# A change to a kernel

A Trainium2 kernel in Tile. Each change is traced through the code before it is run; then its result is given, and at the end why.

## The inputs

From the reference program:

~~~python
D_MODEL = 1024
BATCH = 1
SEQ = 256
DEPTH = 2
N_META = 16
BLOCK = 128
N_A_LAYERS = DEPTH // 2
N_B_LAYERS = DEPTH - N_A_LAYERS
CONV_WIDTH = 31
N_HEADS = 8
HEAD_DIM = D_MODEL // (2 * N_HEADS)
V_DIM = 2 * HEAD_DIM
ROT_DIM = HEAD_DIM // 4
ROPE_THETA = 500000.0
PEER_HEADS = 8
PEER_KEYS = 128
PEER_EXPERTS = PEER_KEYS * PEER_KEYS
PEER_HALF = 128
PEER_QDIM = 2 * PEER_HALF
PEER_TOPK = 16
PEER_CHUNK = 128
EPS = 1e-6
kernel_name = "yoco_conformer_diffattn_peer"
_drawn_inputs = setup_inputs
def setup_inputs(seed: int = 0) -> dict:
    key = jax.random.key(seed)
    ks = jax.random.split(key, 32)
    D = D_MODEL
    nrm = lambda k, shape, scale: jax.random.normal(k, shape, jnp.float32) * scale
    gain = lambda k, shape: 1.0 + 0.01 * jax.random.normal(k, shape, jnp.float32)
    return {
        "x": nrm(ks[0], (BATCH, SEQ, D), 1.0),
        "meta_tokens": nrm(ks[1], (N_META, D), 1.0),
        "a_norm_g": gain(ks[2], (N_A_LAYERS, D)),
        "a_pw1_w": nrm(ks[3], (N_A_LAYERS, D, 2 * D), D ** -0.5),
        "a_pw1_b": nrm(ks[4], (N_A_LAYERS, 2 * D), 0.01),
        "a_dw_w": nrm(ks[5], (N_A_LAYERS, CONV_WIDTH, D), CONV_WIDTH ** -0.5),
        "a_dw_b": nrm(ks[6], (N_A_LAYERS, D), 0.01),
        "a_ln_g": gain(ks[7], (N_A_LAYERS, D)),
        "a_ln_b": nrm(ks[8], (N_A_LAYERS, D), 0.01),
        "a_pw2_w": nrm(ks[9], (N_A_LAYERS, D, D), D ** -0.5),
        "a_pw2_b": nrm(ks[10], (N_A_LAYERS, D), 0.01),
        "kv_norm_g": gain(ks[11], (D,)),
        "w_kv": nrm(ks[12], (D, 2 * N_HEADS * HEAD_DIM + N_HEADS * V_DIM), D ** -0.5),
        "b_norm_g": gain(ks[13], (N_B_LAYERS, D)),
        "b_wq": nrm(ks[14], (N_B_LAYERS, D, 2 * N_HEADS * HEAD_DIM), D ** -0.5),
        "b_lambda_q1": nrm(ks[15], (N_B_LAYERS, HEAD_DIM), 0.1),
        "b_lambda_k1": nrm(ks[16], (N_B_LAYERS, HEAD_DIM), 0.1),
        "b_lambda_q2": nrm(ks[17], (N_B_LAYERS, HEAD_DIM), 0.1),
        "b_lambda_k2": nrm(ks[18], (N_B_LAYERS, HEAD_DIM), 0.1),
        "b_subln_g": gain(ks[19], (N_B_LAYERS, V_DIM)),
        "b_wo": nrm(ks[20], (N_B_LAYERS, N_HEADS * V_DIM, D), D ** -0.5),
        "f_norm_g": gain(ks[21], (DEPTH, D)),
        "f_wq": nrm(ks[22], (DEPTH, D, PEER_HEADS * PEER_QDIM), D ** -0.5),
        "f_subkey1": nrm(ks[23], (DEPTH, PEER_KEYS, PEER_HALF), PEER_HALF ** -0.5),
        "f_subkey2": nrm(ks[24], (DEPTH, PEER_KEYS, PEER_HALF), PEER_HALF ** -0.5),
        "f_u": nrm(ks[25], (DEPTH, PEER_EXPERTS, D), D ** -0.5),
        "f_v": nrm(ks[26], (DEPTH, PEER_EXPERTS, D), D ** -0.5),
        "final_norm_g": gain(ks[27], (D,)),
    }
def setup_inputs(seed=0):
    import zlib
    import numpy as np
    out = dict(_drawn_inputs(seed))
    spreads = {}
    factors = {'a_norm_g': 8.0,
     'a_pw1_b': 5.938,
     'a_dw_b': 2.875,
     'a_ln_g': 6.556,
     'a_ln_b': 6.433,
     'a_pw2_b': 3.569,
     'kv_norm_g': 8.0,
     'b_norm_g': 8.0,
     'b_lambda_k2': 4.131,
     'b_subln_g': 8.0,
     'f_norm_g': 8.0,
     'f_wq': 3.056,
     'f_subkey1': 3.121,
     'f_subkey2': 3.115,
     'f_u': 3.423,
     'f_v': 3.048,
     'final_norm_g': 6.238}
    for name, (base, spread) in spreads.items():
        noise = np.random.default_rng([zlib.crc32(name.encode()), seed]).standard_normal(out[name].shape)
        drawn = base * np.exp(spread * noise) if base else spread * noise
        out[name] = __import__('jax').numpy.asarray(drawn.astype(out[name].dtype))
    for name, factor in factors.items():
        out[name] = (out[name] * factor).astype(out[name].dtype)
    return out
~~~

## The kernel

This version passes the check below. Parts that the changes do not touch are left out, as marked.

~~~python
import math
from contextlib import ExitStack
import numpy as np
import concourse.bass as bass
import concourse.tile as tile
from concourse import mybir
F32 = mybir.dt.float32
F32R = mybir.dt.float32r
I32 = mybir.dt.int32
U32 = mybir.dt.uint32
AF = mybir.ActivationFunctionType
ALU = mybir.AluOpType
AX = mybir.AxisListType
P = 128
D = 1024
ND = D // P
M = 16
N = 256
T = M + N
CW = 31
# ... lines 21 to 23 left out
VECS = ["a_norm", "dw_b", "ln_g", "ln_b", "pw2_b", "kv_norm", "b_norm", "f_norm0", "f_norm1",
        "pw1_ba", "pw1_bg"]
VI = {n: i for i, n in enumerate(VECS)}
C_IDENT, C_IOTA, C_FOLD = 0, 128, 256
# ... lines 28 to 41 stand in the diff
    c = np.zeros((P, CW_TOT), np.float32)
    c[:, C_IDENT:C_IDENT + P] = np.eye(P, dtype=np.float32)
    c[:, C_IOTA:C_IOTA + P] = np.arange(P, dtype=np.float32)[None]
    for p in range(P):
# ... lines 46 to 52 left out
    ct = np.ones((P, T), np.float32)
    st = np.zeros((P, T), np.float32)
    for comp in range(2):
        for half in range(2):
            b = comp * 64 + half * 8
            ct[b:b + 8] = cos.T
# ... lines 59 to 66 stand in the diff
    V, S, PE, SY, GP = nc.vector, nc.scalar, nc.tensor, nc.sync, nc.gpsimd
    PSUM = bass.MemoryType.PSUM
    root = ExitStack()
    def pool(st, name, bufs, side="left", space=None):
        kw = dict(name=name, bufs=bufs)
        if space is not None:
            kw["space"] = space
        else:
            kw["side"] = side
# ... lines 76 to 82 stand in the diff
    rawp = pool(stc, "raw", 3, "right")
    hlp = pool(stc, "hl", 5, "right")
    hT = cp.tile([P, ND, T], F32, name="hT")
    vec = cp.tile([P, len(VECS), ND], F32, name="vec")
# ... lines 87 to 93 left out
    ident = cst[:, C_IDENT:C_IDENT + P]
    iota = cst[:, C_IOTA:C_IOTA + P]
    fold = cst[:, C_FOLD:C_FOLD + M]
    def vcol(name, dt):
        return vec[:, VI[name], dt:dt + 1]
    def bank():
        return psp.tile([P, 512], F32, name="mm", bufs=4)
    def half_pair():
        return [psp.tile([P, 512], F32, name="acc", bufs=2) for _ in range(2)]
    H = ND // 2
# ... lines 104 to 106 left out
        def __init__(self, src, n, quick=False):
# ... lines 108 to 134 left out
        def fetch(self):
            if self.at < len(self.blocks):
                w = wpool.tile([P, ND, P], F32, name="w")
                SY.dma_start(out=w, in_=self.blocks[self.at])
                self.held.append(w)
                self.at += 1
# ... lines 141 to 153 left out
    def mm24(out, parts, xh, xl, c0, n, halves=(0, 1)):
# ... lines 155 to 161 left out
    def rsqrt(wk, ps_ap, n, scale, tag="", then=None):
# ... lines 163 to 165 left out
        V.tensor_scalar(out=v, in0=ps_ap, scalar1=scale, scalar2=EPS, op0=ALU.mult, op1=ALU.add)
        S.activation(s, v, AF.Sqrt)
        if then is not None:
            preload(then)
        V.reciprocal(out=r, in_=s)
        V.tensor_tensor(out=s, in0=r, in1=r, op=ALU.mult)
        V.scalar_tensor_tensor(out=s, in0=s, scalar=-0.5, in1=v, op0=ALU.mult, op1=ALU.mult)
# ... lines 173 to 192 stand in the diff
        return r
    def spread_rows(rt, chunks, n):
        tp = bank()
        for j, (c, w) in enumerate(chunks):
            PE.matmul(tp[:, c:c + w], lhsT=rt[0:w, j:j + 1].to_broadcast([w, P]), rhs=ident[0:w, 0:w],
                      start=True, stop=True)
        return tp[:, 0:n]
    def mm8(out, w, x, c0, n):
        for j in range(ND):
            PE.matmul(out, lhsT=w[:, j, :], rhs=x[:, j, c0:c0 + n], start=(j == 0), stop=(j == ND - 1))
    def split_x(src, hi, lo):
        S.activation(hi, src, AF.Copy)
        V.tensor_tensor(out=lo, in0=src, in1=hi.bitcast(F32), op=ALU.subtract)
    def gain_split(gname, xh, xl, c0, n):
        for d in range(ND):
            S.activation(xh[:, d, :], hT[:, d, c0:c0 + n], AF.Copy, scale=vcol(gname, d))
            V.scalar_tensor_tensor(out=xl[:, d, :], in0=hT[:, d, c0:c0 + n], scalar=vcol(gname, d),
                                   in1=xh[:, d, :].bitcast(F32), op0=ALU.mult, op1=ALU.subtract)
# ... lines 211 to 254 stand in the diff
        dw = lp.tile([P, ND, CW], F32, name="dw")
        SY.dma_start(out=dw, in_=a["dw"])
        xh = lp.tile([P, ND, T], F32R, name="xh")
        xl = lp.tile([P, ND, T], F32R, name="xl")
        gain_split("a_norm", xh, xl, 0, T)
# ... lines 260 to 266 stand in the diff
                rstd = up.tile([P, T], F32, name="rbc", bufs=1)
                S.activation(rstd, spread_rows(stat(sqs, ALL, "c", then=AF.Sigmoid), ALL, T), AF.Copy)
                box["r"] = rstd
            rstd = box["r"]
# ... lines 271 to 278 left out
            u = up.tile([P, CW - 1 + T], F32, name="u", bufs=LAG + 2)
            V.memset(u[:, 0:CW - 1], 0.0)
            V.tensor_tensor(out=u[:, CW - 1:], in0=acc[:, :T], in1=rstd, op=ALU.mult)
            V.scalar_tensor_tensor(out=u[:, CW - 1:], in0=u[:, CW - 1:], scalar=vcol("pw1_ba", i),
# ... lines 283 to 365 stand in the diff
        def constants():
            SY.dma_start(out=mask, in_=a["cst"][:, C_MASK:C_MASK + P])
# ... lines 368 to 382 stand in the diff
        def gained(gname, c0, n, x):
            for d in range(ND):
                S.activation(x[:, d, :], hT[:, d, c0:c0 + n], AF.Copy, scale=vcol(gname, d))
        def inputs(*widths):
            x = wk.tile([P, ND * T], F32, name="xin", bufs=1)
            r, c = [], 0
            for n in widths:
# ... lines 390 to 416 stand in the diff
            pu = wk.tile([P, M], U32, name="pu")
            scr = wk.tile([P, M * M], F32, name="scr2", bufs=1)
            top16(cand.rearrange("p a b -> p (a b)"), ts, pu, scr)
            return ts, pu
        def resolve(pu, idx, out):
            ru = wk.tile([P, 2, M], U32, name="ru")
            V.tensor_scalar(out=ru[:, 0], in0=pu, scalar1=4, scalar2=None, op0=ALU.logical_shift_right)
            V.tensor_scalar(out=ru[:, 1], in0=pu, scalar1=15, scalar2=None, op0=ALU.bitwise_and)
            rf = wk.tile([P, 2, M], F32, name="rf")
            V.tensor_copy(rf, ru)
            xf = wk.tile([P, 2, M], F32, name="xf")
            V.tensor_copy(xf, idx)
            oh = wk.tile([P, 2 * M, M], F32, name="oh", bufs=1)
            V.tensor_tensor(out=oh, in0=rf.rearrange("p a b -> p (a b)").unsqueeze(2).to_broadcast([P, 2 * M, M]),
                            in1=iota[:, 0:M].unsqueeze(1).to_broadcast([P, 2 * M, M]), op=ALU.is_equal)
            oh4 = oh.rearrange("p (h k) r -> p h k r", h=2)
            V.tensor_tensor(out=oh4, in0=oh4, in1=xf.unsqueeze(2).to_broadcast([P, 2, M, M]), op=ALU.mult)
            ev = wk.tile([P, 2, M], F32, name="ev")
            V.tensor_reduce(out=ev, in_=oh4, axis=AX.X, op=ALU.add)
            V.scalar_tensor_tensor(out=ev[:, 0], in0=ev[:, 0], scalar=128.0, in1=ev[:, 1], op0=ALU.mult, op1=ALU.add)
            V.tensor_copy(out, ev[:, 0])
        def gates(ts, rts, g):
            sm = wk.tile([P, 1], F32, name="sm")
            V.tensor_scalar(out=g, in0=ts, scalar1=ts[:, 0:1], scalar2=None, op0=ALU.subtract)
            S.activation(g, g, AF.Exp, scale=rts, accum_out=sm)
# ... lines 442 to 475 stand in the diff
            for half in range(2):
                mps = bank()
                for h in range(8):
                    PE.matmul(mps[:, 0:P], lhsT=zz[:, half, h, :], rhs=sk[:, 0, half, :],
                              start=(h == 0), stop=(h == 7))
                scr = wk.tile([P, P], F32, name="scr")
                top16(mps[:, 0:P], mvals[:, half], midx[:, half], scr)
                yield
            tv, pu = candidates(mvals[:, 0], mvals[:, 1])
# ... lines 485 to 488 left out
            chosen[0, 2, 0] = (meidx, mgate)
            yield
        class Phase:
            def __init__(self, layer, t, heads):
                self.layer, self.t, self.heads = layer, t, heads
# ... lines 494 to 502 stand in the diff
                    c0, n = cols(self.t)
                    for d in range(ND):
                        PE.matmul(self.acc[d // H][:, (d % H) * P:(d % H + 1) * P], lhsT=hT[:, d, c0:c0 + n],
                                  rhs=ident, start=(d % H == 0), stop=False, skip_group_check=True)
            def end(self):
                self.done = True
# ... lines 509 to 515 stand in the diff
                  (1, 0): Phase(1, 0, 8), (1, 1): Phase(1, 1, 8)}
        class Group:
            def __init__(self, layer, t, h):
                self.ph, self.h = phases[layer, t], h
# ... lines 520 to 534 stand in the diff
                S.activation(d, d, AF.Gelu, scale=self.ph.rt)
            def weigh(self, k):
# ... lines 537 to 543 stand in the diff
                    self.ph.sums()
                first = fresh and self.layer == 0
                last = k == M - 1 and self.h == self.ph.heads - 1
                out = self.ph.acc
# ... lines 548 to 552 left out
                    g = wk.tile([P, P], F32, name="dg", bufs=4)
                    S.activation(g, ident, AF.Copy, scale=w)
                for half in range(2):
                    PE.matmul(out[half], lhsT=g, rhs=r[:, half * 512:(half + 1) * 512], start=first, stop=last,
                              skip_group_check=self.layer == 1)
                if last:
                    self.ph.end()
        def wait(layer, t):
            while not phases[layer, t].done:
                yield True
        def fold_meta():
            mo = phases[0, 2].row
            tp = bank()
# ... lines 566 to 569 left out
        def fold_rows(t):
            c0, n = cols(t)
            row = phases[0, t].row
            for half in range(2):
                tp = bank()
                for j in range(H):
                    d = half * H + j
                    PE.transpose(tp[:, j * P:(j + 1) * P], row[:, d * P:(d + 1) * P], ident)
                h_ = hT[:, half * H:(half + 1) * H, c0:c0 + n]
                V.tensor_tensor(out=h_, in0=tp.rearrange("p (d m) -> p d m", d=H), in1=h_, op=ALU.add)
# ... lines 580 to 591 stand in the diff
            V.tensor_tensor(out=lpr, in0=lv[:, :, 0], in1=lv[:, :, 1], op=ALU.mult)
            lps = bank()
            PE.matmul(lps[:, 0:2], lhsT=one1[0:64, :].to_broadcast([64, P]), rhs=lpr, start=True, stop=True)
            S.activation(lam, lps[:, 0:2], AF.Exp)
            V.scalar_tensor_tensor(out=lam[:, 0:1], in0=lam[:, 0:1], scalar=LAM_INIT, in1=lam[:, 1:2],
                                   op0=ALU.add, op1=ALU.subtract)
            V.tensor_scalar(out=subg, in0=subg, scalar1=1.0 - LAM_INIT, scalar2=None, op0=ALU.mult)
        def attention(t):
# ... lines 600 to 606 stand in the diff
            rt = stat(squares(lambda d: hT[:, d, c0:c0 + n], n), chunks, "a%d" % t)
            yield
# ... lines 609 to 617 stand in the diff
            yield
            gained("b_norm", q0_, P, xb)
            yield
            if t == 0:
                box["kT"] = lp.tile([P, 8, T], F32, name="zk")
            kT = box["kT"]
            if t == 0:
# ... lines 625 to 632 stand in the diff
                for h in range(h0, h0 + m):
                    V.tensor_scalar(out=osb[:, h], in0=osb[:, h], scalar1=r[:, h - h0:h - h0 + 1], scalar2=None,
                                    op0=ALU.mult)
                    tp = bank()
# ... lines 637 to 640 left out
            for h in range(8):
                acc = bank()
                mm8(acc[:, :n], weights.get(), xk, 0, n)
                rotate(acc, n, rope[:, 0, c0:c0 + n], rope[:, 1, c0:c0 + n], kT[:, h, c0:c0 + n])
                yield
# ... lines 646 to 652 stand in the diff
                mx = wk.tile([P, 2], F32, name="mx")
                scs = []
                for c in range(2):
                    sc = bank()
                    PE.matmul(sc[:, 0:nk], lhsT=qT[c * 64:(c + 1) * 64, :], rhs=kT[c * 64:(c + 1) * 64, h, 0:nk],
                              start=True, stop=True)
                    scs.append(sc)
                for c in range(2):
                    sc = scs[c]
# ... lines 662 to 670 stand in the diff
                acc = bank()
                if t == 0:
                    mm8(acc[:, :n], w, xk, 0, n)
                    vt = wk.tile([P, n], F32, name="vt", bufs=1)
                    S.activation(vt, acc[:, :n], AF.Copy)
                    tp = bank()
# ... lines 677 to 691 left out
                at = wk.tile([P, 3, P], F32, name="at", bufs=1)
# ... lines 693 to 707 left out
            for b in range(ND):
                acc = bank()
# ... lines 710 to 712 left out
        def ready_layer1(t):
            c0, n = cols(t)
            ph = phases[1, t]
            rt = stat(squares(lambda d: hT[:, d, c0:c0 + n], n), [(0, P)], "f%d" % t)
            ph.rt = rt[:, 0:1]
            yield
# ... lines 719 to 725 stand in the diff
        def final(t):
# ... lines 727 to 740 stand in the diff
                                       op0=ALU.mult, op1=ALU.mult)
                SY.dma_start(out=out_ap[t * P:(t + 1) * P, k * 512:(k + 1) * 512], in_=y)
# ... lines 743 to 778 stand in the diff
            tp = bank()
# ... lines 780 to 786 stand in the diff
            lambdas()
            yield from wait(0, 0)
            yield from fold_rows(0)
            yield from wait(0, 2)
            fold_meta()
            yield
            yield from attention(0)
            yield from ready_layer1(0)
            yield from wait(0, 1)
# ... lines 796 to 802 stand in the diff
        order = [(0, 0, h) for h in range(8)]
        bg = background()
        order.insert(META_AT, (0, 2, 0))
        order += [(l, t, h) for l, t in ((0, 1), (1, 0), (1, 1)) for h in range(8)]
        credit, left, slots = 0.0, True, []
        total = M * len(order)
        for s in range(total + SUB + VLAG):
            if s < total:
                if s % M == 0:
                    key = order[s // M]
                    while key not in chosen:
                        assert not next(bg), key
                    cur = Group(*key)
                    if cur.ph.xps is None:
# ... lines 817 to 826 stand in the diff
                while left and credit >= 1.0:
                    credit -= 1.0
                    said = next(bg, 0)
# ... lines 830 to 838 left out
            if s % SUB == SUB - 1 and s < total:
                cur.gelu(s % M - SUB + 1)
        for _ in bg:
            pass
# ... lines 843 to 851 stand in the diff
def pcols(v):
    return v.reshape(-1, P).T
def pack_inputs(i):
    i = {k: np.asarray(v) for k, v in i.items()}
# ... lines 856 to 863 left out
    sk = np.stack([i["f_subkey1"], i["f_subkey2"]], axis=1).transpose(0, 3, 1, 2)
    r = {
# ... lines 866 to 870 left out
        "pw2": pack_blocks(i["a_pw2_w"][0]),
        "wkvq": np.stack([pack_blocks(wkv[:, :D]), pack_blocks(i["b_wq"][0]), pack_blocks(wkv[:, D:])],
                         axis=1).reshape(3 * ND, P, ND, P),
# ... lines 874 to 883 stand in the diff
        "subg": i["b_subln_g"][0].reshape(P, 1),
    }
    return {k: np.ascontiguousarray(v) for k, v in r.items()}
# ... lines 887 to 899 left out
~~~

## The check

Each version is built for the chip and then run in the instruction-level simulator with its race detector on. The run must end, and the outputs must be finite and agree with the reference within bounds. A version can fail by a data race, a semaphore race, a deadlock, NaN or inf, wrong values, a read of memory that it has not written, or a refusal by the build. The simulator fills memory that was never written with NaN and refuses most reads of bytes that still belong to an earlier tile. Tile gives a tile its slot at its first write; tiles of one tag take their slots in the order in which the code first writes them, while other ready work may be reordered; a deadlock over slots is found when the kernel is built.

## Change 1, to the kernel above

~~~diff
--- before.py
+++ after.py
@@ -28,14 +28,16 @@
 C_LOW = 272
 C_MASK = C_LOW
 C_ROPE = C_MASK + 128
-CW_TOT = C_ROPE + 4 * T
-PE_TAPS = 13
-LAG = 3
-NU = 9
-NV = 12
+CW_TOT = C_ROPE + 2 * T
+JOINT_TAPS = 14
+FIRST_TAPS = 16
+REST_TAPS = 12
+LATE = (5, 6, 7)
+LAG = 2
+NR = 10
 NW = 5
-VLAG = 2
-SUB = 4
+VLAG = 1
+SUB = 2
 META_AT = 8
 RATE = {(0, 0): 1.15, (0, 1): 1.1, (1, 0): 1.2, (1, 1): 0.3}
 def shape_consts():
@@ -59,8 +61,6 @@
             st[b:b + 8] = sin.T if half else -sin.T
     c[:, C_ROPE:C_ROPE + T] = ct
     c[:, C_ROPE + T:C_ROPE + 2 * T] = st
-    c[:, C_ROPE + 2 * T:C_ROPE + 3 * T] = ct * np.float32(0.125)
-    c[:, C_ROPE + 3 * T:C_ROPE + 4 * T] = st * np.float32(0.125)
     return c
 def build(tc, a, out_ap):
     nc = tc.nc
@@ -76,7 +76,7 @@
         return st.enter_context(tc.tile_pool(**kw))
     cp = pool(root, "consts", 1)
     wpool = pool(root, "w", NW)
-    vrp = pool(root, "vr", NV)
+    rp = pool(root, "rows", NR)
     keep = pool(root, "keep", 1)
     psp = pool(root, "pst", 1, space=PSUM)
     stc = ExitStack()
@@ -173,20 +173,20 @@
         V.scalar_tensor_tensor(out=r, in0=s, scalar=1.5, in1=r, op0=ALU.add, op1=ALU.mult)
         return r
     def pair(src, d, n):
-        s0 = keep.tile([P, T], F32, name="sa", bufs=4)[:, 0:n]
+        s0 = keep.tile([P, T], F32, name="sa", bufs=2)[:, 0:n]
         s1 = keep.tile([P, T], F32, name="sb", bufs=2)[:, 0:n]
         S.activation(s0, src(d), AF.Square)
         S.activation(s1, src(d + 1), AF.Square)
         V.tensor_tensor(out=s0, in0=s0, in1=s1, op=ALU.add)
         return s0
     def squares(src, n):
-        return [pair(src, d, n) for d in range(0, ND, 2)]
+        return (pair(src, d, n) for d in range(0, ND, 2))
     def stat(sq, chunks, tag, then=None):
         tp = bank()
         for i, x in enumerate(sq):
             for j, (c, w) in enumerate(chunks):
                 PE.matmul(tp[:, j:j + 1], lhsT=x[:, c:c + P], rhs=one1, start=(i == 0 and j == 0),
-                          stop=(i == len(sq) - 1), skip_group_check=True)
+                          stop=(i == H - 1), skip_group_check=True)
         n = len(chunks)
         r = keep.tile([P, n], F32, name="st" + tag)
         V.tensor_copy(r, rsqrt(keep, tp[:, 0:n], n, 1.0 / D, tag="n%d" % n, then=then))
@@ -211,44 +211,63 @@
     ALL = [(0, M), (M, P), (M + P, P)]
     PART = [(0, M + P, [(0, M), (M, P)]), (M + P, P, [(0, P)])]
     cc = keep.tile([P, 3 * D], F32, name="vcc")[:, 0:ND * T].rearrange("p (d t) -> p d t", d=ND)
-    ycat = keep.tile([P, ND * T], F32, name="oo")
     meanw = keep.tile([P, 1], F32, name="meanw")
     V.memset(meanw, 1.0 / D)
+    means = {}
+    def mean_part(i, c0, n):
+        if not means:
+            means["t"] = bank()
+        PE.matmul(means["t"][:, c0:c0 + n], lhsT=meanw.to_broadcast([P, P]), rhs=cc[:, i, c0:c0 + n],
+                  start=len(means) == 1, stop=i == ND - 1, skip_group_check=True)
+        means[i, c0] = True
     def layer_norm(part):
         c0, n, chunks = PART[part]
-        mean = bank()
-        for d in range(ND):
-            PE.matmul(mean[:, :n], lhsT=meanw.to_broadcast([P, P]), rhs=cc[:, d, c0:c0 + n], start=(d == 0),
-                      stop=(d == ND - 1))
-        yield
         def centred(d):
             x = cc[:, d, c0:c0 + n]
-            V.tensor_tensor(out=x, in0=x, in1=mean[:, :n], op=ALU.subtract)
+            V.tensor_tensor(out=x, in0=x, in1=means["t"][:, c0:c0 + n], op=ALU.subtract)
             return x
         sq = []
         for d in range(0, ND, 2):
             sq.append(pair(centred, d, n))
             yield
         rt = stat(sq, chunks, "ln%d" % part, then=AF.Silu)
+        yield
         rs = spread_rows(rt, chunks, n)
-        yield
-        y = ycat[:, ND * c0:ND * (c0 + n)].rearrange("p (d n) -> p d n", d=ND)
         for d in range(ND):
-            t = keep.tile([P, T], F32, name="sb", bufs=2)[:, 0:n]
-            V.tensor_tensor(out=t, in0=cc[:, d, c0:c0 + n], in1=rs, op=ALU.mult)
-            S.activation(y[:, d, :], t, AF.Silu, scale=vcol("ln_g", d), bias=vcol("ln_b", d))
-            yield
-        normed[part] = y
-    normed = {}
+            x = cc[:, d, c0:c0 + n]
+            V.tensor_tensor(out=x, in0=x, in1=rs, op=ALU.mult)
+            S.activation(x, x, AF.Silu, scale=vcol("ln_g", d), bias=vcol("ln_b", d))
+            if d % 4 == 3:
+                yield
     pw2 = []
-    def point(part):
+    def point(part, after=None):
         c0, n, _ = PART[part]
+        together = 3 if part == 0 else 0
+        accs = [bank() for _ in range(together)]
+        for d in range(ND if together else 0):
+            for b, acc in enumerate(accs):
+                PE.matmul(acc[:, :n], lhsT=pw2[b][:, d, :], rhs=cc[:, d, c0:c0 + n], start=(d == 0),
+                          stop=(d == ND - 1))
         for b in range(ND):
-            acc = bank()
-            mm8(acc[:, :n], pw2[b], normed[part], 0, n)
             h_ = hT[:, b, c0:c0 + n]
-            V.scalar_tensor_tensor(out=h_, in0=acc[:, :n], scalar=vcol("pw2_b", b), in1=h_, op0=ALU.add, op1=ALU.add)
-            yield
+            if b < together:
+                acc = accs[b]
+            else:
+                acc = bank()
+                if part:
+                    PE.matmul(acc[:, :n], lhsT=ident, rhs=h_, start=True, stop=False)
+                for d in range(ND):
+                    PE.matmul(acc[:, :n], lhsT=pw2[b][:, d, :], rhs=cc[:, d, c0:c0 + n],
+                              start=(d == 0 and not part), stop=(d == ND - 1))
+            if part:
+                S.activation(h_, acc[:, :n], AF.Identity, bias=vcol("pw2_b", b))
+            else:
+                V.scalar_tensor_tensor(out=h_, in0=acc[:, :n], scalar=vcol("pw2_b", b), in1=h_, op0=ALU.add,
+                                       op1=ALU.add)
+            if after is not None:
+                after(b)
+            yield
+    box = {}
     def conv():
         st = ExitStack()
         lp = pool(st, "cl", 1, "right")
@@ -260,7 +279,7 @@
         sqs = squares(lambda d: hT[:, d, :], T)
         up = pool(st, "cu", 3, "right")
         dg = pool(st, "cd", 4, "right")
-        held, us, box = {}, {}, {}
+        held, us = {}, {}
         def cb(b, acc):
             i = b // 2
             if b == 0:
@@ -283,83 +302,108 @@
                                    in1=held.pop(i), op0=ALU.add, op1=ALU.mult)
             us[i] = u
             if i >= LAG:
-                for _ in taps([i - LAG], 0, T):
-                    pass
-        diags = {}
-        def taps(tiles, c0, n, hold=False):
-            cps = {}
-            for i in tiles:
-                cps[i] = psp.tile([P, 512], F32, name="acc", bufs=2)
-                for k in range(PE_TAPS):
-                    if (i, k) in diags:
-                        g = diags.pop((i, k))
-                    else:
-                        g = dg.tile([P, P], F32, name="dk" if hold else "dg", bufs=2 * PE_TAPS if hold else 4)
-                        S.activation(g, ident, AF.Copy, scale=dw[:, i, k:k + 1])
-                        if hold:
-                            diags[i, k] = g
-                    PE.matmul(cps[i][:, :n], lhsT=g, rhs=us[i][:, c0 + k:c0 + k + n], start=(k == 0),
-                              stop=(k == PE_TAPS - 1))
-            for k in range(PE_TAPS, CW):
-                for i in tiles:
-                    y = cc[:, i, c0:c0 + n]
-                    x = us[i][:, c0 + k:c0 + k + n]
-                    if k == PE_TAPS:
-                        V.tensor_scalar(out=y, in0=x, scalar1=dw[:, i, k:k + 1], scalar2=vcol("dw_b", i),
-                                        op0=ALU.mult, op1=ALU.add)
-                    else:
-                        V.scalar_tensor_tensor(out=y, in0=x, scalar=dw[:, i, k:k + 1], in1=y,
-                                               op0=ALU.mult, op1=ALU.add)
-                    yield
-            for i in tiles:
-                y = cc[:, i, c0:c0 + n]
-                V.tensor_tensor(out=y, in0=cps[i][:, :n], in1=y, op=ALU.add)
-            yield
+                first_taps(i - LAG)
+        wide = {}
+        def build(i):
+            t = rp.tile([P, 2 * D], F32, name="row").rearrange("p (k c) -> p k c", k=FIRST_TAPS)
+            wide[i] = t
+            for k in range(FIRST_TAPS):
+                S.activation(t[:, k, :], ident, AF.Copy, scale=dw[:, i, k:k + 1])
+                yield
+        def first_taps(i):
+            late = i in LATE
+            n, m = (M + P, FIRST_TAPS) if late else (T, JOINT_TAPS)
+            cp = on_pe(i, 0, n, m)
+            for _ in on_dve(i, cp, 0, n, m):
+                pass
+            if i:
+                mean_part(i - 1, 0, M + P if i - 1 in LATE else T)
+        def on_pe(i, c0, n, m):
+            cp = psp.tile([P, 512], F32, name="acc", bufs=2)
+            for k in range(m):
+                if i in LATE:
+                    g = wide[i][:, k, :]
+                else:
+                    g = dg.tile([P, P], F32, name="dg")
+                    S.activation(g, ident, AF.Copy, scale=dw[:, i, k:k + 1])
+                PE.matmul(cp[:, :n], lhsT=g, rhs=us[i][:, c0 + k:c0 + k + n], start=(k == 0), stop=(k == m - 1))
+            return cp
+        def on_dve(i, cp, c0, n, m):
+            y = cc[:, i, c0:c0 + n]
+            for k in range(m, CW):
+                x = us[i][:, c0 + k:c0 + k + n]
+                if k == m:
+                    V.tensor_scalar(out=y, in0=x, scalar1=dw[:, i, k:k + 1], scalar2=vcol("dw_b", i),
+                                    op0=ALU.mult, op1=ALU.add)
+                else:
+                    V.scalar_tensor_tensor(out=y, in0=x, scalar=dw[:, i, k:k + 1], in1=y,
+                                           op0=ALU.mult, op1=ALU.add)
+                yield
+            V.tensor_tensor(out=y, in0=cp[:, :n], in1=y, op=ALU.add)
+            yield
+        def builds_():
+            for i in LATE:
+                yield from build(i)
+        builds = builds_()
+        next(builds)
         src = streams["pw1"]
         for b in range(src.n):
             parts = src.get()
             acc = bank()
             mm24(acc[:, :T], parts, xh, xl, 0, T)
             cb(b, acc)
+            if b >= 2:
+                for _ in range(4):
+                    next(builds, None)
             if b == 7:
                 for j in range(ND):
-                    w = vrp.tile([P, ND, P], F32, name="vrow")
+                    if j % 2 == 0:
+                        two = rp.tile([P, 2 * D], F32, name="row").rearrange("p (a d n) -> p a d n", a=2, d=ND)
+                    w = two[:, j % 2]
                     SY.dma_start(out=w, in_=a["pw2"][j])
                     pw2.append(w)
                 for _ in range(NW - 1):
                     weights.fetch()
-        for _ in taps([ND - LAG], 0, T):
-            pass
-        pair_ = [ND - 2, ND - 1]
-        for _ in taps(pair_, 0, M + P, True):
-            pass
+        for i in range(ND - LAG, ND):
+            first_taps(i)
+        mean_part(ND - 1, 0, M + P)
+        cps = {}
+        for i in LATE[:2]:
+            cps[i] = on_pe(i, M + P, P, REST_TAPS)
+        def rest():
+            for i in LATE:
+                if i not in cps:
+                    cps[i] = on_pe(i, M + P, P, REST_TAPS)
+                yield from on_dve(i, cps[i], M + P, P, REST_TAPS)
+                mean_part(i, M + P, P)
+        rest_ = rest()
+        def fill(n):
+            for _ in range(n):
+                next(rest_, None)
         ln = layer_norm(0)
-        rest = taps(pair_, M + P, P)
-        next(ln)
-        for n_ in (3, 3, 3, 3, 6, 2, 2, 2, 2, 2, 2, 2):
-            for _ in range(n_):
-                next(rest, None)
+        for n_ in (3, 3, 3, 3, 9):
             next(ln)
+            fill(n_)
         for _ in ln:
             pass
-        for _ in rest:
-            pass
-        st.close()
+        box["fill"] = fill
+        return st
     def top16(src, vals, idx, scr):
         V.max(out=vals[:, 0:8], in_=src)
         V.max_index(out=idx[:, 0:8], in_max=vals[:, 0:8], in_values=src)
         V.match_replace(out=scr, in_to_replace=vals[:, 0:8], in_values=src, imm_value=NEG)
         V.max(out=vals[:, 8:16], in_=scr)
         V.max_index(out=idx[:, 8:16], in_max=vals[:, 8:16], in_values=scr)
-    def trunk():
+    def trunk(st_conv):
+        st_conv.close()
+        stc.close()
         st = ExitStack()
         lp = pool(st, "tl", 1)
         wk = pool(st, "tw", 2)
-        urp = pool(st, "ur", NU)
         sk = lp.tile([P, 2, 2, P], F32, name="sk")
         for layer in range(2):
             SY.dma_start(out=sk[:, layer], in_=a["sk"][layer])
-        rope = lp.tile([P, 4, T], F32, name="rope")
+        rope = lp.tile([P, 2, T], F32, name="rope")
         mask = lp.tile([P, P], F32, name="mask")
         lamv = lp.tile([64, 4], F32, name="lamv")
         subg = lp.tile([P, 1], F32, name="subg")
@@ -368,15 +412,14 @@
             SY.dma_start(out=rope.rearrange("p a t -> p (a t)"), in_=a["cst"][:, C_ROPE:])
             SY.dma_start(out=lamv, in_=a["lam"])
             SY.dma_start(out=subg, in_=a["subg"])
-        eidx = [lp.tile([P, 2, 8, M], I32, name="eidx%d" % l) for l in range(2)]
-        gate = [lp.tile([P, 2, 8, M], F32, name="gate%d" % l) for l in range(2)]
+        eidx = [lp.tile([P, 2, 8, M], I32, name="eidx")] * 2
+        gate = [lp.tile([P, 2, 8, M], F32, name="gate")] * 2
         meidx = lp.tile([P, M], I32, name="meidx")
         mgate = lp.tile([P, M], F32, name="mgate")
         mrt = lp.tile([P, 1], F32, name="mrt")
         zz = lp.tile([P, 8, T], F32, name="zk").rearrange("p a b -> p (a b)")[:, 0:16 * P].rearrange(
             "p (a b c) -> p a b c", a=2, b=8)
         GP.memset(zz, 0.0)
-        box = {}
         lam = lp.tile([P, 2], F32, name="lamx")
         def cols(t):
             return M + t * P, P
@@ -390,27 +433,8 @@
                 r.append(x[:, c:c + ND * n].rearrange("p (d n) -> p d n", d=ND))
                 c += ND * n
             return r
-        def rows_of(x, c, name="xrow"):
-            r = lp.tile([P, D], F32, name="xrow", bufs=3)
-            for half in range(2):
-                tp = bank()
-                for j in range(H):
-                    src = x[:, half * H + j, c:c + P]
-                    PE.transpose(tp[:, j * P:(j + 1) * P], src, ident)
-                S.activation(r[:, half * 512:(half + 1) * 512], tp, AF.Copy)
-            return r
-        def rows_of_meta(x):
-            r = lp.tile([P, D], F32, name="xrow", bufs=3)
-            for half in range(2):
-                tp = bank()
-                for j in range(H):
-                    rep = wk.tile([P, 8, M], F32, name="rep")
-                    V.tensor_copy(rep, x[:, half * H + j, 0:M].unsqueeze(1).to_broadcast([P, 8, M]))
-                    PE.transpose(tp[:, j * P:(j + 1) * P], rep.rearrange("p a b -> p (a b)"), ident)
-                S.activation(r[:, half * 512:(half + 1) * 512], tp, AF.Copy)
-            return r
         def candidates(v1, v2):
-            cand = wk.tile([P, M, M], F32, name="cand")
+            cand = wk.tile([P, M, M], F32, name="cand", bufs=1)
             V.tensor_tensor(out=cand, in0=v1.unsqueeze(2).to_broadcast([P, M, M]),
                             in1=v2.unsqueeze(1).to_broadcast([P, M, M]), op=ALU.add)
             ts = wk.tile([P, M], F32, name="ts")
@@ -442,34 +466,41 @@
             V.reciprocal(out=sm, in_=sm)
             V.tensor_scalar(out=g, in0=g, scalar1=sm, scalar2=None, op0=ALU.mult)
         chosen = {}
+        def query(h, half, w, xq, n, off):
+            acc = bank()
+            mm8(acc[:, :n], w, xq, 0, n)
+            q = wk.tile([P, T], F32, name="qsb")[:, 0:n]
+            S.activation(q, acc[:, :n], AF.Copy)
+            if off:
+                S.activation(zz[:, half, h, h * M:(h + 1) * M], acc[:, 0:M], AF.Copy)
+            return q
+        def ranked(layer, half, q, n, vals, idxu):
+            sc = bank()
+            for i in range(n):
+                PE.matmul(sc[:, i * P:(i + 1) * P], lhsT=q[:, i * P:(i + 1) * P], rhs=sk[:, layer, half, :],
+                          start=True, stop=True)
+            for i in range(n):
+                scr = wk.tile([P, P], F32, name="scr")
+                top16(sc[:, i * P:(i + 1) * P], vals[:, i, half, :], idxu[:, i, half, :], scr)
+                yield
+        def picked(layer, h, ts, vals, idxu, rts):
+            for i, t in enumerate(ts):
+                tv, pu = candidates(vals[:, i, 0], vals[:, i, 1])
+                yield
+                resolve(pu, idxu[:, i], eidx[layer][:, t, h])
+                yield
+                gates(tv, rts[t] if layer == 0 else rts[0], gate[layer][:, t, h])
+                chosen[layer, t, h] = (eidx[layer][:, t, h], gate[layer][:, t, h])
+                yield
         def choose(layer, h, xq, n, ts, off, rts, blocks=None):
             vals = wk.tile([P, 2, 2, M], F32, name="vals")
             idxu = wk.tile([P, 2, 2, M], U32, name="idxu")
             for half in range(2):
                 w = blocks[half] if blocks else weights.get()
-                acc = bank()
-                mm8(acc[:, :n], w, xq, 0, n)
-                q = wk.tile([P, T], F32, name="qsb")[:, 0:n]
-                S.activation(q, acc[:, :n], AF.Copy)
-                if off:
-                    S.activation(zz[:, half, h, h * M:(h + 1) * M], acc[:, 0:M], AF.Copy)
-                yield
-                sc = bank()
-                for i, t in enumerate(ts):
-                    PE.matmul(sc[:, i * P:(i + 1) * P], lhsT=q[:, off + i * P:off + (i + 1) * P],
-                              rhs=sk[:, layer, half, :], start=True, stop=True)
-                for i, t in enumerate(ts):
-                    scr = wk.tile([P, P], F32, name="scr")
-                    top16(sc[:, i * P:(i + 1) * P], vals[:, i, half, :], idxu[:, i, half, :], scr)
-                    yield
-            for i, t in enumerate(ts):
-                tv, pu = candidates(vals[:, i, 0], vals[:, i, 1])
-                yield
-                resolve(pu, idxu[:, i], eidx[layer][:, t, h])
-                yield
-                gates(tv, rts[i], gate[layer][:, t, h])
-                chosen[layer, t, h] = (eidx[layer][:, t, h], gate[layer][:, t, h])
-                yield
+                q = query(h, half, w, xq, n, off)
+                yield
+                yield from ranked(layer, half, q[:, off:], len(ts), vals, idxu)
+            yield from picked(layer, h, ts, vals, idxu, rts)
         def choose_meta():
             mvals = wk.tile([P, 2, M], F32, name="mvals", bufs=1)
             midx = wk.tile([P, 2, M], U32, name="midx", bufs=1)
@@ -494,9 +525,14 @@
                 self.acc, self.xps, self.done = None, None, False
             def begin(self):
                 self.xps = psp.tile([P, D], F32, name="xps", bufs=1)
-                for half in range(2):
-                    S.activation(self.xps[:, half * 512:(half + 1) * 512],
-                                 self.xrow[:, half * 512:(half + 1) * 512], AF.Copy)
+                x, c = self.src
+                for j in range(ND):
+                    part = x[:, j, c:c + P]
+                    if self.t == 2:
+                        rep = wk.tile([P, 8, M], F32, name="rep")
+                        V.tensor_copy(rep, x[:, j, 0:M].unsqueeze(1).to_broadcast([P, 8, M]))
+                        part = rep.rearrange("p a b -> p (a b)")
+                    PE.transpose(self.xps[:, j * P:(j + 1) * P], part, ident)
             def sums(self):
                 self.acc = half_pair()
                 if self.layer == 1:
@@ -509,7 +545,7 @@
                 if (self.layer, self.t) == (1, 1):
                     return
                 n = M if self.t == 2 else P
-                self.row = vrp.tile([P, D], F32, name="vrow")[0:n]
+                self.row = rp.tile([P, 2 * D], F32, name="row")[0:n, 0:D]
                 S.activation(self.row[:, 0:512], self.acc[0][0:n], AF.Copy)
                 V.tensor_copy(self.row[:, 512:1024], self.acc[1][0:n])
         phases = {(0, 0): Phase(0, 0, 8), (0, 2): Phase(0, 2, 1), (0, 1): Phase(0, 1, 8),
@@ -520,15 +556,15 @@
                 self.layer, self.t = layer, t
                 self.e, self.g = chosen.pop((layer, t, h))
                 self.dot = wk.tile([P, M], F32, name="dot", bufs=3)
-                self.urows, self.vrows = {}, {}
-            def fetch(self, k, v):
-                r = (vrp if v else urp).tile([P, D], F32, name="vrow" if v else "urow")
-                GP.indirect_dma_start(out=r, out_offset=None, in_=a[("fv%d" if v else "fu%d") % self.layer],
+                self.rows = {}
+            def fetch(self, k):
+                r = rp.tile([P, 2 * D], F32, name="row")
+                GP.indirect_dma_start(out=r, out_offset=None, in_=a["fuv%d" % self.layer],
                                       in_offset=bass.IndirectOffsetOnAxis(ap=self.e[:, k:k + 1], axis=0))
-                (self.vrows if v else self.urows)[k] = r
+                self.rows[k] = r
             def product(self, k):
-                r = self.urows.pop(k)
-                V.scalar_tensor_tensor(out=r, in0=r, scalar=1.0, in1=self.ph.xps, op0=ALU.mult, op1=ALU.mult,
+                u = self.rows[k][:, 0:D]
+                V.scalar_tensor_tensor(out=u, in0=u, scalar=1.0, in1=self.ph.xps, op0=ALU.mult, op1=ALU.mult,
                                        accum_out=self.dot[:, k:k + 1])
             def gelu(self, k):
                 d = self.dot[:, k:k + SUB]
@@ -537,7 +573,7 @@
                 d = self.dot[:, k:k + SUB]
                 V.tensor_tensor(out=d, in0=d, in1=self.g[:, k:k + SUB], op=ALU.mult)
             def add(self, k):
-                r = self.vrows.pop(k)
+                r = self.rows.pop(k)[:, D:2 * D]
                 w = self.dot[:, k:k + 1]
                 fresh = self.ph.acc is None
                 if fresh:
@@ -580,12 +616,11 @@
                 yield
         swap = list(range(8, 16)) + list(range(8)) + list(range(16, 32))
         def rotate(acc, n, ct, st_, out):
-            t = wk.tile([P, n], F32, name="rt%d" % n)
-            r = wk.tile([P, n], F32, name="rr%d" % n)
+            t = wk.tile([P, M + P], F32, name="rt")[:, 0:n]
             V.stream_shuffle(out=t, in_=acc[:, :n], mask=swap)
-            V.tensor_tensor(out=r, in0=acc[:, :n], in1=ct, op=ALU.mult)
+            V.tensor_tensor(out=out, in0=acc[:, :n], in1=ct, op=ALU.mult)
             V.tensor_tensor(out=t, in0=t, in1=st_, op=ALU.mult)
-            V.tensor_tensor(out=out, in0=r, in1=t, op=ALU.add)
+            V.tensor_tensor(out=out, in0=out, in1=t, op=ALU.add)
         def lambdas():
             lpr = lp.tile([64, 2], F32, name="lpr")
             lv = lamv.rearrange("p (a b) -> p a b", b=2)
@@ -600,7 +635,6 @@
             q0_, _ = cols(t)
             c0 = 0 if t == 0 else q0_
             n = q0_ + P - c0
-            qo = q0_ - c0
             chunks = [(0, M), (M, P)] if t == 0 else [(0, P)]
             tok = len(chunks) - 1
             nk = q0_ + P
@@ -609,9 +643,6 @@
             rstd = spread_rows(rt, chunks, n)
             for i in range(2):
                 V.tensor_tensor(out=rope[:, i, c0:c0 + n], in0=rope[:, i, c0:c0 + n], in1=rstd, op=ALU.mult)
-            for i in range(2, 4):
-                V.tensor_tensor(out=rope[:, i, q0_:q0_ + P], in0=rope[:, i, q0_:q0_ + P], in1=rstd[:, qo:qo + P],
-                                op=ALU.mult)
             yield
             xk, xb = inputs(n, P)
             gained("kv_norm", c0, n, xk)
@@ -625,8 +656,7 @@
                 v = keep.tile([P, 3 * D], F32, name="vcc").rearrange("p (i h c) -> p i h c", i=3, h=8)
                 box["vc"] = [v[0:M, 0], v[:, 1], v[:, 2]]
             vc = box["vc"]
-            oo = keep.tile([P, ND * T], F32, name="oo")[:, 0:2 * D].rearrange("p (i h c) -> p i h c", i=2, h=8)
-            osb, oh = oo[:, 0], oo[:, 1]
+            osb = oh = wk.tile([P, 8, P], F32, name="osb", bufs=1)
             ss = wk.tile([P, 8], F32, name="ss", bufs=1)
             def subln(h0, m):
                 r = rsqrt(wk, ss[:, h0:h0 + m], m, 1.0 / P, tag="o")
@@ -646,7 +676,7 @@
                 acc = bank()
                 mm8(acc[:, :P], weights.get(), xb, 0, P)
                 qT = wk.tile([P, P], F32, name="qT")
-                rotate(acc, P, rope[:, 2, q0_:q0_ + P], rope[:, 3, q0_:q0_ + P], qT)
+                rotate(acc, P, rope[:, 0, q0_:q0_ + P], rope[:, 1, q0_:q0_ + P], qT)
                 yield
                 e = wk.tile([P, 2, T], F32, name="e", bufs=1)
                 sm = wk.tile([P, 2], F32, name="sma")
@@ -662,9 +692,9 @@
                     dg = sc[:, nk - P:nk]
                     V.tensor_tensor(out=dg, in0=dg, in1=mask, op=ALU.min)
                     V.tensor_reduce(out=mx[:, c:c + 1], in_=sc[:, 0:nk], axis=AX.X, op=ALU.max)
-                V.tensor_scalar(out=mx, in0=mx, scalar1=-1.0, scalar2=None, op0=ALU.mult)
+                V.tensor_scalar(out=mx, in0=mx, scalar1=-0.125, scalar2=None, op0=ALU.mult)
                 for c in range(2):
-                    S.activation(e[:, c, 0:nk], scs[c][:, 0:nk], AF.Exp, bias=mx[:, c:c + 1],
+                    S.activation(e[:, c, 0:nk], scs[c][:, 0:nk], AF.Exp, bias=mx[:, c:c + 1], scale=0.125,
                                  accum_out=sm[:, c:c + 1])
                 yield
                 w = weights.get()
@@ -719,7 +749,7 @@
             xq, = inputs(n)
             gained("f_norm1", c0, n, xq)
             yield
-            ph.xrow = rows_of(xq, 0)
+            ph.src = (xq, 0)
             yield
             for h in range(8):
                 yield from choose(1, h, xq, n, [t], 0, [ph.rt])
@@ -727,14 +757,14 @@
             c0, n = cols(t)
             src = phases[1, t].acc if t else [phases[1, t].row[:, k * 512:(k + 1) * 512] for k in range(2)]
             ss = wk.tile([P, 2], F32, name="fss", bufs=1)
-            x = vrp.tile([P, D], F32, name="vrow")
+            xo = rp.tile([P, 2 * D], F32, name="row")
+            x, o = xo[:, 0:D], xo[:, D:2 * D]
             for k in range(2):
                 S.activation(x[:, k * 512:(k + 1) * 512], src[k], AF.Square, accum_out=ss[:, k:k + 1])
             s1 = wk.tile([P, 1], F32, name="fs1", bufs=1)
             V.tensor_tensor(out=s1, in0=ss[:, 0:1], in1=ss[:, 1:2], op=ALU.add)
             r = rsqrt(wk, s1, 1, 1.0 / D, tag="f")
             yield
-            o = vrp.tile([P, D], F32, name="vrow")
             for k in range(2):
                 y = o[:, k * 512:(k + 1) * 512]
                 V.scalar_tensor_tensor(out=y, in0=src[k], scalar=r, in1=box["grow"][:, k * 512:(k + 1) * 512],
@@ -743,36 +773,61 @@
             yield
         xq0, = inputs(T)
         rts0 = [None, None]
+        def gain(part, d):
+            c0, n, _ = PART[part]
+            S.activation(xq0[:, d, c0:c0 + n], hT[:, d, c0:c0 + n], AF.Copy, scale=vcol("f_norm0", d))
         def take(part):
             c0, n, chunks = PART[part]
-            gained("f_norm0", c0, n, xq0[:, :, c0:c0 + n])
             rt = stat(squares(lambda d: hT[:, d, c0:c0 + n], n), chunks, "f%d" % part)
             rts0[part] = phases[0, part].rt = rt[:, len(chunks) - 1:len(chunks)]
             return rt
-        def alone(h, part, blocks):
-            c0, n, chunks = PART[part]
-            return choose(0, h, xq0[:, :, c0:c0 + n], n, [part], n - P, [rts0[part]], blocks)
+        c0, n, _ = PART[0]
+        xa = xq0[:, :, 0:n]
         first = [[weights.get(), weights.get()] for _ in range(2)]
+        fill = box["fill"]
         ln = layer_norm(1)
-        for _ in point(0):
-            next(ln, None)
-            next(ln, None)
+        steps = 0
+        for b, _ in enumerate(point(0, lambda b: gain(0, b))):
+            fill(9)
+            if b >= 6:
+                next(ln, None)
+        fill(100)
+        one = choose(0, 0, xa, n, [0], M, rts0, first[0])
+        for _ in range(5):
+            next(one)
         rt0 = take(0)
-        for _ in alone(0, 0, first[0]):
+        phases[0, 0].src = (xq0, M)
+        phases[0, 0].begin()
+        for _ in one:
             pass
-        phases[0, 0].xrow = rows_of(xq0, M)
         for _ in ln:
             pass
         def background():
-            yield from alone(1, 0, first[1])
-            yield from point(1)
+            for b, _ in enumerate(point(1, lambda b: gain(1, b))):
+                if b % 2:
+                    yield
+            yield from choose(0, 1, xa, n, [0], M, rts0, first[1])
             take(1)
-            yield
-            phases[0, 1].xrow = rows_of(xq0, M + P)
-            yield
+            phases[0, 1].src = (xq0, M + P)
+            yield
+            later = []
             for h in range(2):
-                yield from alone(h, 1, first[h])
-            phases[0, 2].xrow = rows_of_meta(xq0)
+                for half in range(2):
+                    acc = bank()
+                    mm8(acc[:, :P], first[h][half], xq0[:, :, M + P:], 0, P)
+                    q = wk.tile([P, P], F32, name="qlate", bufs=4)
+                    S.activation(q, acc[:, :P], AF.Copy)
+                    later.append(q)
+                    yield
+            yield from choose(0, 2, xq0, T, [0, 1], M, rts0)
+            for h in range(2):
+                vals = wk.tile([P, 2, 2, M], F32, name="vals")
+                idxu = wk.tile([P, 2, 2, M], U32, name="idxu")
+                for half in range(2):
+                    yield from ranked(0, half, later[2 * h + half], 1, vals, idxu)
+                yield from picked(0, h, [1], vals, idxu, rts0)
+            yield from choose(0, 3, xq0, T, [0, 1], M, rts0)
+            phases[0, 2].src = (xq0, 0)
             phases[0, 2].rt = mrt
             rep = wk.tile([P, 8, M], F32, name="rep")[0:M]
             V.tensor_copy(rep, ident[0:M, 0:M].unsqueeze(1).to_broadcast([M, 8, M]))
@@ -780,7 +835,7 @@
             PE.matmul(tp[:, 0:1], lhsT=rep.rearrange("p a b -> p (a b)"), rhs=rt0[0:M, 0:1], start=True, stop=True)
             V.tensor_copy(mrt, tp[:, 0:1])
             yield
-            for h in range(2, 8):
+            for h in range(4, 8):
                 yield from choose(0, h, xq0, T, [0, 1], M, rts0)
             constants()
             yield from choose_meta()
@@ -796,7 +851,7 @@
             yield from fold_rows(1)
             yield from attention(1)
             yield from ready_layer1(1)
-            box["grow"] = lp.tile([P, D], F32, name="xrow", bufs=3)
+            box["grow"] = lp.tile([P, 8, T], F32, name="zk").rearrange("p a b -> p (a b)")[:, 0:D]
             SY.dma_start(out=box["grow"], in_=a["fg"].to_broadcast([P, D]))
             yield from wait(1, 0)
             yield from final(0)
@@ -817,10 +872,7 @@
                         cur.ph.begin()
                     rate = RATE[cur.layer, min(cur.t, 1)]
                 slots.append((cur, s % M))
-                cur.fetch(s % M, False)
-            if SUB <= s < total + SUB:
-                g, k = slots[s - SUB]
-                g.fetch(k, True)
+                cur.fetch(s % M)
             if s < total:
                 cur.product(s % M)
                 credit += rate
@@ -843,9 +895,7 @@
         for _ in final(1):
             pass
         st.close()
-    conv()
-    stc.close()
-    trunk()
+    trunk(conv())
     root.close()
 def pack_blocks(w):
     return w.reshape(ND, P, -1, P).transpose(2, 1, 0, 3)
@@ -874,10 +924,8 @@
         "wo": pack_blocks(i["b_wo"][0]),
         "fwq": np.stack([pack_blocks(i["f_wq"][l]) for l in range(2)]),
         "sk": sk,
-        "fu0": i["f_u"][0],
-        "fu1": i["f_u"][1],
-        "fv0": i["f_v"][0],
-        "fv1": i["f_v"][1],
+        "fuv0": np.concatenate([i["f_u"][0], i["f_v"][0]], axis=1),
+        "fuv1": np.concatenate([i["f_u"][1], i["f_v"][1]], axis=1),
         "fg": i["final_norm_g"].reshape(1, D),
         "lam": np.stack([i["b_lambda_q1"][0], i["b_lambda_k1"][0], i["b_lambda_q2"][0],
                          i["b_lambda_k2"][0]], axis=1),
~~~

### Trace

1. Hunks in order.
 - Constants: `LAG` 2, `NR` 10, `VLAG` 1, `SUB` 2; the rope table halves.
 - Pools: `vr` and `ur` become `rp`, tag "row", 10 slots of 8192 B.
 - `pair`: "sa" goes from 4 slots to 2; `squares` becomes a generator; `stat` stops at `i == H - 1`.
 - `layer_norm`: means accumulate in one "mm" bank; the result stays in `cc`.
 - `point`: three accumulators together for part 0; a residual matmul for part 1.
 - Convolution: wide tap tiles for 5, 6, 7; the rest is deferred through `box["fill"]`.
 - `trunk`: closes the conv pools; `eidx` and `gate` are shared by the layers; `choose` is split up.
 - `Phase`, `Group`: transposes go straight into `xps`; one gather brings u and v.
 - Attention scaling, `final`, the start of the trunk, `background`, input packing.

2. Taps. Do the wide tiles exist before use? `next(builds)` gives one step, and b = 2..14 give 4 each, so 53 steps precede `cb(15)`, which calls `first_taps(5)`; 3 x 16 = 48 are needed. 16 x 128 = 2048 elements fills a row. u has 4 slots; u5, u6 and u7 stay live, which fits. `cps[7]` takes an "acc" slot after `on_dve(5)` has added `cps[5]`.

3. Mean bank. After `means["t"] = bank()` the length is 1, so only the first matmul has `start`. It covers columns 0:272 for i = 0 and clears the bank once. Tiles 5 to 7 add 0:144 and later 144:272. The Trainium skill's PSUM page says a matmul without the first flag adds where the bit is set; all columns were set by i = 0. The sums are right. This bank stays live until `layer_norm(1)` has centred.

4. Deferred rest. Each of the three `on_dve` runs yields 19 + 1 = 20 times, so 60, and the 61st step runs the last `mean_part`. The fills give 3+3+3+3+9 = 21 in conv and 7 x 9 = 63 up to b = 6, which is 84. So `layer_norm(1)` starts, in code order, after its means are complete. These steps read `us` and `dw` after `st_conv.close()`; whether a read after its pool's close is ordered against later pools is not settled by the printed lines. This stays open.

5. Row slots. Three wide tiles and four pw2 pairs are 7 of 10. In the main loop pw2 holds 4 until `point(1)`, and a gathered row lives until its `add`, SUB + VLAG = 3 trips later, so about 4 more. This fits. `product` writes columns 0:1024 of a row and `add` reads 1024:2048, so the in-place product leaves v intact; `fuv0` is u then v along axis 1.

6. Shared tiles. Can `eidx` of layer 1 overwrite layer 0's? `attention(0)` runs after `wait(0, 0)`, so token tile 0 is consumed; token tile 1 likewise waits for (0, 1). The single "xin" is re-taken by `attention(0)` after `wait(0, 2)`, done at s = 143 + 3 = 146, while (0, 1) begins at s = 144. The transposes from `xq0` precede it.

7. The "sa" slots. `squares` is now lazy, so `stat` consumes each pair before tracing the next. But `layer_norm` still does `sq.append(pair(centred, d, n))` four times with a `yield` after each, and reads none before `stat(sq, ...)`. Does two slots suffice there? Take part 0: the third sa needs sa0 released. The stat matmuls for i = 0 read only sa0 and write `tp`; nothing in them needs the third pair, and no "mm" tile is first written between the pairs. They can be moved ahead, so part 0 can proceed.

8. Part 1 is interleaved. In the `point(0)` loop, `if b >= 6: next(ln, None)` runs twice: at b = 6 pair d = 0 (call it A0), at b = 7 pair d = 2 (A1). Both sa slots are taken. Next comes `for _ in range(5): next(one)`, then `rt0 = take(0)`. Only after `one` is exhausted does `for _ in ln` trace pairs d = 4 and 6 and the stat of part 1.

9. `take(0)` calls `stat(squares(...))`. Its `tp` (T1) is an "mm" tile. Its first pair needs an sa tile B0, first written by `S.activation(s0, src(d), AF.Square)`. T1's first write is the matmul with `lhsT=x[:, c:c + P]`, x = B0. So T1 cannot be written before B0.

10. Who frees a slot for B0? A0 and A1 are read only by the part-1 stat matmuls (besides their own pair's add), which write that call's `tp` (T2). T2 is also tag "mm", and in code it is first written after T1. Tiles of a tag are first written in code order, so T2 waits for T1, T1 for B0, B0 for the release of A0 or A1, and that release for T2. The cycle closes and needs no timing. Could reordering move the part-1 stat forward, as in step 7? That would write T2 before T1, which the tag order forbids. The old code had 4 sa slots; even with A0 and A1 held, the lazy `take(0)` would have found free ones.

11. Remaining places. `one` stops at its fifth yield, after `candidates`, so `gates` reads `rts0[0]` after `take(0)` set it. The score scale 0.125 moves into Exp with bias -0.125 times the maximum: consistent. `zz` is filled for h = 0..7 before `choose_meta`. `grow` takes the "zk" slot after the last use of `kT`.

12. Ranking. The sa/mm cycle holds on every schedule and is found when slots are assigned, before any simulated instruction. The reads after the conv pools' close in step 4 are only a doubt, and would show later or as a refusal. The forecast is a slot deadlock, with A0 and A1 holding both sa slots against `take(0)`.

Verdict before the run: it deadlocks (chance of passing: 8 in 100).

### Result

The version deadlocked.

~~~text
DeadlockException: Deadlock detected!
Tile w_1419 (needed by I-1420, InstDMACopy from kernel.py::138) is waiting for a slot of tag 'w' (without tag= or offset=, a tile's tag is its name) of pool 'w' (bufs=5); all of that tag's slots are held by w_1417, w_644, w_646, w_648, w_650.
Tile sa_1634 (needed by I-1636, InstActivation from kernel.py::178) is waiting for a slot of tag 'sa' (without tag= or offset=, a tile's tag is its name) of pool 'keep' (bufs=2); all of that tag's slots are held by sa_1556, sa_1574.
Tile rep_4158 (needed by I-4159, InstTensorCopy from kernel.py::533) is waiting for a slot of tag 'rep' (without tag= or offset=, a tile's tag is its name) of pool 'tw' (bufs=2); all of that tag's slots are held by rep_2764, rep_4155.
Tile sb_1649 (needed by I-1651, InstActivation from kernel.py::179) is waiting for a slot of tag 'sb' (without tag= or offset=, a tile's tag is its name) of pool 'keep' (bufs=2); all of that tag's slots are held by sb_1635, sb_1642.
Tile xps_4154 (needed by I-4157, InstMatmult from kernel.py::535) is waiting for a slot of tag 'xps' (without tag= or offset=, a tile's tag is its name) of pool 'pst' (bufs=1); all of that tag's slots are held by xps_1673.
Tile row_1918 (needed by I-1921, InstDMACopy from kernel.py::562) is waiting for a slot of tag 'row' (without tag= or offset=, a tile's tag is its name) of pool 'rows' (bufs=10); all of that tag's slots are held by row_1751, row_1780, row_1810, row_1840, row_1876, row_1900, row_632, row_635, row_638, row_641.
If the tiles on a line above must be live at the same time, raise bufs= for their tag or give some of them another tag.
  line 943, in kernel: with tile.TileContext(nc) as tc:
~~~

## Trying a fix

Steps 8 to 10 found this: `sa_1556` and `sa_1574` are the early part-1 pairs A0 and A1, and `sa_1634` is the first pair of `take(0)`. A repair has to trace the early pairs after T1; moving them into the loop over `one` needs no space.

~~~diff
--- before.py
+++ after.py
@@ -787,9 +787,6 @@
         fill = box["fill"]
         ln = layer_norm(1)
-        steps = 0
-        for b, _ in enumerate(point(0, lambda b: gain(0, b))):
+        for _ in point(0, lambda b: gain(0, b)):
             fill(9)
-            if b >= 6:
-                next(ln, None)
         fill(100)
         one = choose(0, 0, xa, n, [0], M, rts0, first[0])
@@ -800,5 +797,5 @@
         phases[0, 0].begin()
         for _ in one:
-            pass
+            next(ln, None)
         for _ in ln:
             pass
~~~

After its fifth yield `one` has two yields left and takes no "mm" tile, so the same two pairs are traced there. T1 is then written before T2, and the part-1 stat matmuls can free "sa" slots for the last two pairs. No tile is added. The waits on "w", "rep", "sb", "xps" and "row" look like followers. The conv tiles read after their pools close remain the chief risk. Chance of passing: 62 in 100.

The patched version passed the check.

The run confirms that the slot deadlock is gone, on the checker; the patched version was not run on a chip. "A repair has to trace the early pairs after T1" is too strong: four "sa" slots would also break the cycle, as step 10 shows. The messages name the holders of the "sa" slots but no "mm" tile. The order of T1 and T2 comes from the code, and the patch, which changes only when the two early pairs are traced, bears it out. The patch cures the fault; it moves those pairs from the last blocks of `point(0)` to after `take(0)`.

## Why change 1 failed

The rule is the one that the section on the check states: tiles of one tag are first written in the order in which the code writes them. So tiles that leave another user of their tag no slot must not depend, for their release, on a second tag's tile that comes after one which that user can write only once it has its slot. Before the change, `pair` had four "sa" slots, and the loop over `point(0)` took two steps of `ln` for each block, so the pairs and the stat of part 1 were all traced before `take(0)`.

On a chip. The build stops while the instructions are being ordered, so no program exists and nothing reaches a chip.

The trace in hindsight. The forecast was right, and steps 8 to 10 decided it: "Both sa slots are taken", then the order of the two `tp` tiles. The counts of steps 4 and 11 hold again: 60 yields with the 61st step finishing the means, 21 and 84 fills, five yields of `one`. Steps 5 and 6 lean on left-out lines for when `add` runs. The doubt in step 4, reads after `st_conv.close()`, was not settled by the failure. The patched version keeps that order and passed the simulator, which settles it for the checker only.

To carry over. When tiles of a tag are held across another user of the tag and leave it too few slots, because slots were cut or a generator now holds them longer, check whether their reader first writes a tile of a second tag that the other user must first write earlier.
